# A change to a kernel

A Trainium2 kernel in raw Bass. Each change is traced through the code before it is run; then its result is given, and at the end why.

## The inputs

From the reference program:

~~~python
D_MODEL = 1024
BATCH = 1
SEQ = 512
DEPTH = 1
CHUNK = 64
LEFT_CHUNKS = 8
BAND = (LEFT_CHUNKS + 1) * CHUNK
N_HEADS = 8
HEAD_DIM = 64
D_ATTN = N_HEADS * HEAD_DIM
D_CONV = 512
CONV_K = 31
MAX_REL = 128
D_FF = 2816
FFN_CONV_K = 3
EPS = 1e-6
NEG_INF = -1e30
IN_WIDTHS = (D_ATTN, D_ATTN, D_ATTN, D_CONV, D_CONV, D_MODEL, D_MODEL)
D_IN = D_ATTN * 3 + D_CONV * 2 + D_MODEL * 2
DEPTH_2 = 2
N_MIXERS = 2
PLE_DIM = 256
NEG_BIG = -1e30
A_HEADS = 16
A_KV_HEADS = 4
A_GROUP = A_HEADS // A_KV_HEADS
A_HEAD_DIM = D_MODEL // A_HEADS
A_WIDTH = A_HEADS * A_HEAD_DIM
A_KV_WIDTH = A_KV_HEADS * A_HEAD_DIM
A_IN = A_WIDTH + 2 * A_KV_WIDTH + A_WIDTH
WINDOW = 128
BLOCK = 128
B_HEADS = 16
B_NOPE = 64
B_ROPE = 32
B_VDIM = 64
B_WIDTH = B_HEADS * B_VDIM
Q_LORA = 384
KV_LORA = 256
B_IN = Q_LORA + KV_LORA + B_ROPE + B_WIDTH
ROPE_THETA = 10000.0
Q_BLOCK = 128
N_A = (DEPTH_2 + 1) // 2
N_B = DEPTH_2 // 2
_drawn_inputs = setup_inputs
def setup_inputs(seed=0):
    out = dict(first_inputs(seed))
    for name, value in second_inputs(seed + 1).items():
        if name != "x":
            out[name + "_2"] = value
    return out
def setup_inputs(seed=0):
    import zlib
    import numpy as np
    out = dict(_drawn_inputs(seed))
    spreads = {}
    factors = {'b_ada': 3.992,
     'b_in': 8.0,
     'b_dw_conv': 8.0,
     'b_conv_ln': 8.0,
     'b_conv_o': 8.0,
     'b_dw_ffn': 8.0,
     'norm_g_2': 4.574,
     'a_sink_2': 64.0,
     'b_q_norm_2': 8.0,
     'b_kv_norm_2': 8.0,
     'ple_norm_g_2': 13.875}
    for name, (base, spread) in spreads.items():
        noise = np.random.default_rng([zlib.crc32(name.encode()), seed]).standard_normal(out[name].shape)
        drawn = base * np.exp(spread * noise) if base else spread * noise
        out[name] = __import__('jax').numpy.asarray(drawn.astype(out[name].dtype))
    for name, factor in factors.items():
        out[name] = (out[name] * factor).astype(out[name].dtype)
    return out
~~~

## The kernel

This version passes the check below. Parts that the changes do not touch are left out, as marked.

~~~python
from contextlib import ExitStack
import numpy as np
import concourse.bass as bass
from concourse import mybir
F32 = mybir.dt.float32
F32R = mybir.dt.float32r
ALU = mybir.AluOpType
ACT = mybir.ActivationFunctionType
AX = mybir.AxisListType
P = 128
TOK = 512
D = 1024
KT = D // P
# ... lines 14 to 18 left out
D_CONV = 512
CONV_K = 31
PAD = CONV_K - 1
CT = D_CONV // P
# ... lines 23 to 25 left out
FT = D_FF // P
# ... lines 27 to 35 left out
LOWEST = -3e38
# ... lines 37 to 39 left out
WEIGHT_LEAD = 3
# ... lines 41 to 56 left out
VO = {}
N_VECS = 0
# ... lines 59 to 62 left out
ADA_LATE = [2, 4, 3, 5]
# ... lines 64 to 92 left out
def build(nc, t_x, t_w, t_ada, t_vecs, t_ident, t_rope, t_rope_k, t_rel, t_alibi, t_sink, t_p, out):
    with ExitStack() as ctx:
# ... lines 95 to 97 left out
        def sem(name):
            return ctx.enter_context(nc.semaphore(name))
# ... lines 100 to 102 left out
        a_hi = nc.alloc_sbuf_tensor_at("a_hi", [P, KT, TOK], F32R, offset=a_at)
        a_lo = nc.alloc_sbuf_tensor_at("a_lo", [P, KT, TOK], F32R, offset=a_at + 4 * KT * TOK)
# ... lines 105 to 107 left out
        vecs = sb("vecs", [P, N_VECS])
        ident = sb("ident", [P, P])
        ones = sb("ones", [P, P])
        rope = sb("rope", [P, TOK])
        sink = sb("sink", [P, 2, A_HEADS])
        mod = sb("mod", [P, 6 * KT])
        gvec = sb("gvec", [P, 4 * KT])
        c_act = sb("c_act", [P, 2 * KT])
        rs = sb("rs", [P, 3, TOK])
        sq = sb("sq", [P, 2, TOK])
        tmp = sb("tmp", [P, 2, TOK])
# ... lines 119 to 123 left out
        def at(name, kib, shape, dt=F32):
            size = 4 * int(np.prod(shape[1:]))
            assert kib * 1024 + size <= arena_kib * 1024, name
            return nc.alloc_sbuf_tensor_at(name, shape, dt, offset=slab_at + int(kib * 1024))
        qk_hi, qk_lo = at("qk_hi", 0, [P, 8, TOK], F32R), at("qk_lo", 16, [P, 8, TOK], F32R)
        v_hi, v_lo = at("v_hi", 32, [P, NT, D_ATTN], F32R), at("v_lo", 40, [P, NT, D_ATTN], F32R)
        c_acc = at("c_acc", 48, [P, CT, TOK])
        u_pad = at("u_pad", 56, [P, CT, PAD + TOK])
        rel = at("rel", 65, [P, 2, TOK])
# ... lines 133 to 147 stand in the diff
        c_gate = at("c_gate", 97, [P, TOK])
        c_val, gel = sq[:, 1, :], sq[:, 0, :]
        y_d = at("y_d", 0, [P, KT, TOK])
# ... lines 151 to 177 left out
        kr_r = at("kr_r", 88, [P, TOK])
        ps = ctx.enter_context(nc.psum_tensor("ps", [P, 8, TOK], F32))
        consts_in, x_in, rel_in, sink_in = sem("consts_in"), sem("x_in"), [sem(f"rel_in{i}") for i in range(2)], sem("sink_in")
# ... lines 181 to 187 stand in the diff
        sq_ready, sq_used, stat_free, rs_ready = sem("sq_ready"), sem("sq_used"), sem("stat_free"), sem("rs_ready")
        tmp_w, hi_done = sem("tmp_w"), sem("hi_done")
        lin_done = sem("lin_done")
        dve_step, act_step, conv_step = sem("dve_step"), sem("act_step"), sem("conv_step")
        s_done, s_free, m_ready, e_done = sem("s_done"), sem("s_free"), sem("m_ready"), sem("e_done")
        v_half, r_ready, p_ready, p_ready_act, t_done, pt_hi_done, pt_ready = sem("v_half"), sem("r_ready"), sem("p_ready"), sem("p_ready_act"), sem("t_done"), sem("pt_hi_done"), sem("pt_ready")
        rel_ready = sem("rel_ready")
        h_ready = {n: sem("ready_" + n) for n in (
            "h1", "glu_sig", "glu", "conv", "cs", "rope_k", "qk", "v", "o1_half", "o1", "ln_mean", "cv", "gate_sig", "gate_a", "y", "y_f", "x_mix", "h2",
# ... lines 197 to 199 left out
        R = h_ready
        v_step = sem("v_step")
        def v(name, i=0, n=1):
            return vecs[:, VO[name] + i:VO[name] + i + n]
# ... lines 204 to 210 left out
        for f in range(CT):
# ... lines 212 to 262 left out
        attn1 = Attn(H1, 0, half, lambda h: (qk_hi[half(h), h // 2, :], qk_lo[half(h), h // 2, :]),
# ... lines 264 to 305 left out
        def _(sp):
# ... lines 307 to 317 left out
            for k in range(KT):
                sp.wait_ge(R["fin"], k + 1)
                sp.dma_start(out[:, k, :], x[:, k, :]).then_inc(out_done, 16)
# ... lines 321 to 338 stand in the diff
                if h >= 2:
                    pool.wait_ge(m_ready, NT * (h - 1))
# ... lines 341 to 355 stand in the diff
                if layer == 0:
                    pool.wait_ge(R["x_ffn"], KT)
                    pool.dma_start(rope_k[:, :], t_rope_k).then_inc(R["rope_k"], 16)
# ... lines 359 to 362 left out
                else:
                    for g in range(16):
                        pool.wait_ge(R["q_t"], g + 1)
                        pool.tensor_tensor(q3_f[64:96, :], q3_f[64:96, :], q3_r[64:96, :], ALU.add).then_inc(R["q_r"], 1)
# ... lines 367 to 369 left out
        def _(pe):
# ... lines 371 to 385 left out
            def tiles(name, n, src, ready=None, base=0, kt=KT, per=1, between=None):
                for f in range(n):
                    o = free_bank(LT[name] + f)
                    w = weights(CH[name] + f // per)
                    for k in range(kt):
                        if ready is not None:
                            pe.wait_ge(ready, base + k + 1)
# ... lines 393 to 414 left out
            def square_sum(k, n):
# ... lines 416 to 419 left out
                pe.matmul(ps[:, STAT_BANK, :], ones[:, :], sq[:, q % 2, :], start=(k == 0), stop=(k == n - 1)).then_inc(sq_used, 1)
                squares[0] += 1
            def behind(f):
# ... lines 423 to 429 stand in the diff
                    m = pe.matmul(ps[:, MOD_BANK, j:j + 1], acc[:, P * j:P * j + P], ones[:, 0:1], start=True, stop=True)
                m.then_inc(mod_sum, 1)
            def scores(a, h, t):
# ... lines 433 to 440 left out
            def turn(a, h, t):
# ... lines 442 to 451 left out
                for s in range(b, e):
                    m = pe.transpose(ps[:, T_BANK + n % 2, P * s:P * s + P], a.p[:, n % 4, a.p_at + P * (s - b):a.p_at + P * (s - b) + P], ident[:, :])
# ... lines 454 to 467 left out
            def attention(a, before=None, after=None):
                pe.wait_ge(stat_free, events[0])
                for i in range(NT * a.heads + NT + (a in attn3)):
                    h, t = divmod(i, NT)
                    if h < a.heads:
                        if t == 0 and before is not None:
                            before(h)
                        scores(a, h, t)
                    if 0 <= i - 3 < NT * a.heads:
                        turn(a, *divmod(i - 3, NT))
                    if t % 2 == 1 and h >= 1 and a not in attn3:
                        values(a, h - 1, t // 2)
                    if after is not None:
                        after(h, t)
            A, B = (a_hi, a_lo), (b_hi, b_lo)
            pe.wait_ge(ones_set, 1)
            for k in range(KT):
                square_sum(k, KT)
            mod_group(0, acc_a[:, 0, :])
            mod_group(1, acc_a[:, 1, :])
            tiles("glu", 8, A, R["h1"])
            tiles("qk", 8, A)
            token_tiles(LT["v"], CH["v"], 4, A, D_ATTN, KT, 0)
            pe.wait_ge(R["qk"], 8)
# ... lines 492 to 498 stand in the diff
                    m.then_inc(R["ln_sum"], 1)
                if f == 11:
                    pe.wait_ge(R["ln_mean"], CT)
                    for k in range(CT):
                        square_sum(k, CT)
            tiles("gates", 2 * KT, A, between=conv_norm)
            pe.wait_ge(R["qk"], 8)
            pe.wait_ge(R["v"], NT)
# ... lines 507 to 512 stand in the diff
                    o = free_bank(LT["ac"] + 2 * f + j)
                    for k in range(CT):
                        if j:
# ... lines 516 to 523 stand in the diff
                    mod_group(4 + f // 4, acc_b)
            tiles("mix", KT, (y_hi, y_lo), R["y"], between=behind_mix)
            square_sum(KT - 1, KT)
            for k in range(KT):
                square_sum(k, KT)
            with pe.Fori(0, FT // 2) as i:
                for j in range(4):
# ... lines 531 to 534 left out
                    for k in range(KT):
                        if j == 0:
                            pe.wait_ge(R["h2"], k + 1)
                        m = mm3(ps[:, tile % LIN, :], cols(w, P * k), (a_hi[:, k, :], a_lo[:, k, :]), k == 0, k == KT - 1)
# ... lines 539 to 541 left out
            def down(k, n, slot, start, stop, ready):
                pe.wait_ge(w_lo_done, n)
                pe.wait_ge(R["g"], ready)
                w = w_hi[:, slot, :], w_lo[:, slot, :]
# ... lines 546 to 597 left out
            for hf in range(2):
# ... lines 599 to 625 left out
                queries(0)
                queries(1)
                attention(a, before, after)
            rest("b", A, B, R["o3"])
        @block.scalar
        def _(act):
            tmps, his, sqs, rss, steps, evs = [0], [0], [0], [0], [0], [0]
            def split(n):
                if n >= N_CHUNKS:
                    return
                act.wait_ge(w_land[n % RAW], 16 * (n // RAW + 1))
                if n >= SLOTS:
                    act.wait_ge(*used_at[n - SLOTS])
                act.activation(w_hi[:, n % SLOTS, :], w_raw[:, n % RAW, :], ACT.Copy).then_inc(w_hi_done, 1)
            def hi_of_tmp(dst, n=None):
                act.wait_ge(tmp_w, tmps[0] + 1)
                act.activation(dst, tmp[:, tmps[0] % 2, :] if n is None else tmp[:, tmps[0] % 2, 0:n], ACT.Copy).then_inc(hi_done, 1)
                tmps[0] += 1
            def square(src, s, val):
                if s is not None:
                    act.wait_ge(s, val)
                q = sqs[0]
                if q >= 2:
                    act.wait_ge(sq_used, q - 1)
                act.activation(sq[:, q % 2, :], src, ACT.Square).then_inc(sq_ready, 1)
                sqs[0] += 1
            def rsqrt(n):
                act.wait_ge(sq_used, sqs[0])
                act.activation(rs[:, rss[0] % 3, :], ps[:, STAT_BANK, :], ACT.Ln, bias=EPS, scale=1.0 / n).then_inc(stat_free, 1)
                evs[0] += 1
                act.wait_ge(stat_free, evs[0])
                act.activation(rs[:, rss[0] % 3, :], rs[:, rss[0] % 3, :], ACT.Exp, scale=-0.5).then_inc(rs_ready, 1)
                rss[0] += 1
# ... lines 659 to 674 left out
            def norms(a, n):
# ... lines 676 to 680 left out
                act.activation(p, p, ACT.Copy, scale=col[:, 2, n % 4:n % 4 + 1]).then_inc(p_ready_act, 1)
            def turn_hi(a, h, t):
# ... lines 683 to 689 left out
                act.activation(a.pt[0][:, b:e, P * t:P * t + P],
                               ps[:, T_BANK + n % 2, P * b:P * e].rearrange("p (s q) -> p s q", q=P), ACT.Copy).then_inc(pt_hi_done, 1)
            def attention(a, outs, after=None, first=None):
                late = int(a in attn3)
                for i in range(NT * a.heads + NT + 2 + late):
                    h, t = divmod(i, NT)
                    if first is not None:
                        first(h, t)
                    if 0 <= i - 3 < NT * a.heads:
                        turn_hi(a, *divmod(i - 3, NT))
                    if h < a.heads:
                        exps(a, h, t)
                    if 0 <= i - 1 < NT * a.heads:
                        norms(a, a.n0 + i - 1)
                    if after is not None:
                        after(h, t)
                    if t == 1 + late and h >= 3 and h % 2 == 1:
# ... lines 707 to 719 stand in the diff
                tmps[0] += 1
            for f in range(CT):
                for j in range(2):
                    split(CH["glu"] + 2 * f + j + WEIGHT_LEAD)
                act.wait_ge(lin_done, LT["glu"] + 2 * f + 2)
                if f:
                    act.wait_ge(R["glu"], f)
                act.activation(sig[:, :], ps[:, (LT["glu"] + 2 * f + 1) % LIN, :], ACT.Sigmoid,
                               bias=v("b_in", BI_GB + f)).then_inc(R["glu_sig"], 1)
            for f in range(8):
                split(CH["qk"] + f + WEIGHT_LEAD)
                hi_of_tmp(qk_hi[:, f, :])
            for j in range(4):
                split(CH["v"] + j + WEIGHT_LEAD)
            for t in range(NT):
                act.wait_ge(lin_done, LT["v"] + t + 1)
                act.activation(v_hi[:, t, :], ps[:, (LT["v"] + t) % LIN, :], ACT.Copy).then_inc(hi_done, 1)
            for j in range(2 * KT):
                split(CH["gates"] + j + WEIGHT_LEAD)
                act.wait_ge(lin_done, LT["gates"] + j + 1)
                dst = x[:, j, :] if j < KT else gate_t[:, j - KT, :]
                act.activation(dst, ps[:, (LT["gates"] + j) % LIN, :], ACT.Sigmoid,
                               bias=v("b_in", BI_A + j)).then_inc(R["gate_sig"], 1)
                if j == 11:
                    for k in range(CT):
                        square(c_acc[:, k, :], R["ln_mean"], k + 1)
                    rsqrt(D_CONV)
                if j == 13:
                    for k in range(CT):
# ... lines 749 to 751 left out
                        act.activation(sq[:, k % 2, :], c_acc[:, k, :], ACT.Sigmoid, bias=v("b_ln", k),
                                       scale=v("g_ln", k)).then_inc(R["cn_sig"], 1)
            act.wait_ge(R["gate_sig"], 2 * KT)
            for k in range(KT):
                act.activation(gate_b[:, k, :], gate_t[:, k, :], ACT.Copy).then_inc(R["gate_sig"], 1)
            act.wait_ge(R["gate_sig"], 3 * KT)
            attention(attn1, outs_of(qk_hi))
            for k in range(CT):
                act.activation(cv_hi[:, k, :], c_acc[:, k, :], ACT.Copy).then_inc(hi_done, 1)
            for f in range(KT):
                split(CH["ac"] + f + WEIGHT_LEAD)
                hi_of_tmp(y_hi[:, f, :])
            for k in range(KT):
                split(CH["mix"] + k + WEIGHT_LEAD)
                square(y_f[:, k, :], R["y_f"], k + 1)
            rsqrt(D)
            for k in range(KT):
                square(x[:, k, :], R["x_mix"], k + 1)
            rsqrt(D)
            act.wait_ge(gains, 4)
            for k in range(KT):
                act.wait_ge(tmp_w, tmps[0] + 1)
                act.activation(a_hi[:, k, :], tmp[:, tmps[0] % 2, :], ACT.Identity,
                               bias=mod[:, 3 * KT + k:3 * KT + k + 1]).then_inc(hi_done, 1)
                tmps[0] += 1
# ... lines 777 to 779 left out
            t0 = tmps[0]
            with act.Fori(0, FT // 2) as i:
                for pair in range(2):
                    for j in range(2):
# ... lines 784 to 787 left out
                        act.activation(w_hi[:, n % SLOTS, :], w_raw[:, n % RAW, :], ACT.Copy).then_inc(w_hi_done, 1)
                    act.wait_ge(tmp_w, i * 2 + (t0 + pair))
                    for j, (c, s, b_at, w_at) in enumerate(((c_val, R["u_val"], 0, 0), (c_gate[:, :], R["u_gate"], FT, FT))):
                        bank = (LT["up"] + 2 * pair + j) % LIN
                        act.wait_ge(lin_done, i * 4 + (LT["up"] + 2 * pair + j + 1))
                        act.activation(c, ps[:, bank, :], ACT.Identity,
                                       bias=vecs[:, bass.ds(i * 2 + (VO["b_dwf"] + b_at + pair), 1)],
                                       scale=vecs[:, bass.ds(i * 2 + (VO["w_dwf"] + 2 * 2 * FT + w_at + pair), 1)])
                        act.activation(u_ff[:, 2 * pair + j, U0:U0 + TOK], ps[:, bank, :], ACT.Copy).then_inc(s, 1)
                    act.wait_ge(R["cf_gate"], i * 4 + (2 * pair + 2))
                    act.activation(gel, c_gate[:, :], ACT.Gelu_apprx_tanh).then_inc(R["gel"], 1)
                    act.wait_ge(tmp_w, i * 2 + (t0 + pair + 1))
                    act.activation(g_hi.rearrange("p k n -> p (k n)")[:, bass.ds(i * (2 * TOK) + pair * TOK, TOK)],
                                   tmp[:, (t0 + pair) % 2, :], ACT.Copy).then_inc(hi_done, 1)
# ... lines 802 to 804 left out
            with act.Fori(0, (FT - 6) // 4) as i:
                for j in range(4):
# ... lines 807 to 809 left out
                    act.activation(w_hi[:, n % SLOTS, :], w_raw[:, n % RAW, :], ACT.Copy).then_inc(w_hi_done, 1)
# ... lines 811 to 815 left out
            def scaled_input(hi, gain, k, s, val):
                square(x[:, k, :], s, val)
                act.activation(hi[:, k, :], x[:, k, :], ACT.Identity, scale=v(gain, k)).then_inc(hi_done, 1)
# ... lines 819 to 879 left out
            for hf in range(2):
                a = attn3[hf]
                split(CH[f"b_v{hf}"] + WEIGHT_LEAD)
                for t in range(NT):
                    act.wait_ge(lin_done, LT[f"b_v{hf}"] + t + 1)
                    act.activation(vb_hi[:, t, :], ps[:, (LT[f"b_v{hf}"] + t) % LIN, :], ACT.Copy).then_inc(hi_done, 1)
                def key_hi(h):
# ... lines 887 to 892 left out
                    act.activation(k3_hi[0:64, h % 2, :], src, ACT.Copy).then_inc(hi_done, 1)
                def query_hi(h):
# ... lines 895 to 897 left out
                    act.activation(q3_hi[0:96, h % 2, :], q3_f[0:96, :], ACT.Copy).then_inc(hi_done, 1)
# ... lines 899 to 915 left out
        def _(dve):
            tmps, his, lin, steps, taps, units, rss, evs = [0], [0], [0], [0], [0], [0], [0], [0]
            def split(n):
                if n >= N_CHUNKS:
                    return
                dve.wait_ge(w_hi_done, n + 1)
                dve.tensor_tensor(w_lo[:, n % SLOTS, :], w_raw[:, n % RAW, :], w_hi[:, n % SLOTS, :].bitcast(F32),
                                  ALU.subtract).then_inc(w_lo_done, 1)
            def step(ins):
                steps[0] += 1
                ins.then_inc(dve_step, 1)
                dve.wait_ge(dve_step, steps[0])
            def lo(dst, src, hi, ready):
                his[0] += 1
                dve.wait_ge(hi_done, his[0])
                return dve.tensor_tensor(dst, src, hi.bitcast(F32), ALU.subtract).then_inc(ready, 1)
            def tmp_slot():
                tmps[0] += 1
                return tmp[:, (tmps[0] - 1) % 2, :]
            def lo_of_tmp(dst, hi, ready, n=TOK):
                lo(dst, tmp[:, (tmps[0] - 1) % 2, 0:n], hi, ready)
# ... lines 937 to 939 left out
            def wait_rs():
                rss[0] += 1
                dve.wait_ge(rs_ready, rss[0])
                return rs[:, (rss[0] - 1) % 3, :]
# ... lines 944 to 957 stand in the diff
                    dve.scalar_tensor_tensor(acc, src, c_act[:, k:k + 1], acc, ALU.mult, ALU.add).then_inc(ada_used, 1)
            def mod_group(g):
                grp = (1, 0, *ADA_LATE)[g]
                dve.wait_ge(mod_sum, g + 1)
                dve.tensor_tensor(mod[:, KT * grp:KT * grp + KT], ps[:, MOD_BANK, 0:KT], v("b_ada", KT * grp, KT),
                                  ALU.add).then_inc(mod_ready, 1)
            def gain(i, name, grp, add):
                dve.scalar_tensor_tensor(gvec[:, KT * i:KT * i + KT], mod[:, KT * grp:KT * grp + KT], add, v(name, 0, KT),
                                         ALU.add, ALU.mult).then_inc(gains, 1)
# ... lines 967 to 981 stand in the diff
                b, e = a.spans[t]
                w, c = P * (e - b), n % 4
                s = ps[:, S_BANK + n % 2, 0:w]
# ... lines 985 to 988 left out
                if a is attn1:
# ... lines 990 to 993 left out
                    bias, least, dst = rel[:, h % 2, TOK - w:TOK], -LOWEST, p1[:, c, 0:w]
                else:
# ... lines 996 to 999 left out
                    bias, least, dst = alibi[:, h % 2, off:off + w], sink[:, 1, g:g + 1], minus_s[:, n % 2, 1:1 + w]
# ... lines 1001 to 1004 left out
                dve.tensor_tensor_reduce(dst, s, bias, -1.0, least, ALU.add, ALU.min, col[:, 0, c:c + 1]).then_inc(m_ready, 1)
# ... lines 1006 to 1009 left out
            def norms(a, n):
# ... lines 1011 to 1015 left out
                dve.tensor_scalar(p, p, col[:, 2, n % 4:n % 4 + 1], None, ALU.mult).then_inc(p_ready, 1)
            def turn_lo(a, h, t):
# ... lines 1018 to 1020 left out
                dve.tensor_tensor(a.pt[1][:, b:e, P * t:P * t + P],
                                  ps[:, T_BANK + n % 2, P * b:P * e].rearrange("p (s q) -> p s q", q=P),
                                  a.pt[0][:, b:e, P * t:P * t + P].bitcast(F32), ALU.subtract).then_inc(pt_ready, 1)
            def attention(a, outs, after=None, first=None):
                half_out, pair_lo = outs
                last = NT * a.heads
                late = int(a in attn3)
                for i in range(last + NT + 3 + late):
                    h, t = divmod(i, NT)
                    if first is not None:
                        first(h, t)
                    if h < a.heads:
                        maxima(a, h, t)
                    if 0 <= i - 1 < last:
                        inverse(a, a.n0 + i - 1)
                    if 0 <= i - 3 < last:
                        turn_lo(a, *divmod(i - 3, NT))
                    if 0 <= i - 1 < last:
                        norms(a, a.n0 + i - 1)
                    if t == late and 2 <= h < a.heads + 2:
                        half_out(h - 2)
                    if after is not None:
                        after(h, t)
                    if t == 2 + late and h >= 3 and h % 2 == 1:
                        pair_lo(h - 2)
            def outs_of(a, op, hi, lo_, half_sem, ready, base=0):
                def half_out(h):
                    rows = half(h)
                    m = op(h, rows, tmp[rows, tmps[0] % 2, :], bank(a.lin(h))[rows, :])
                    if h % 2 == 0:
                        m.then_inc(half_sem, 1)
                    else:
                        m.then_inc(tmp_w, 1)
                        tmps[0] += 1
# ... lines 1055 to 1067 stand in the diff
            mod_group(1)
# ... lines 1069 to 1083 stand in the diff
                    split(CH["glu"] + 2 * f + j + WEIGHT_LEAD)
                src = bank(LT["glu"] + 2 * f)
                dve.wait_ge(R["glu_sig"], f + 1)
                dve.scalar_tensor_tensor(u_pad[:, f, PAD:PAD + TOK], src, v("b_in", BI_GA + f), sig[:, :], ALU.add,
                                         ALU.mult).then_inc(R["glu"], 1)
            dve.wait_ge(R["glu"], CT)
            for f in range(8):
                split(CH["qk"] + f + WEIGHT_LEAD)
                src = bank(LT["qk"] + f)
# ... lines 1093 to 1099 stand in the diff
                conv_taps(5)
            for t in range(NT):
                lo(v_lo[:, t, :], bank(LT["v"] + t), v_hi[:, t, :], R["v"])
            def out1(h, rows, dst, src):
                return dve.tensor_scalar(dst, src, vecs[rows, VO["b_in"] + BI_V + h // 2:VO["b_in"] + BI_V + h // 2 + 1], None, ALU.add)
# ... lines 1105 to 1111 stand in the diff
                        dve.scalar_tensor_tensor(c_acc[:, k, :], ps[:, STAT_BANK, :], -1.0 / D_CONV, c_acc[:, k, :], ALU.mult,
                                                 ALU.add).then_inc(R["ln_mean"], 1)
                if j == 13:
                    r = wait_rs()
                    for k in range(CT):
                        dve.tensor_tensor(c_acc[:, k, :], c_acc[:, k, :], r, ALU.mult).then_inc(R["cn"], 1)
                    for k in range(CT):
                        dve.wait_ge(R["cn_sig"], k + 1)
                        dve.tensor_scalar(c_acc[:, k, :], c_acc[:, k, :], v("g_ln", k), v("b_ln", k), ALU.mult, ALU.add).then_inc(R["cn"], 1)
                        dve.wait_ge(R["cn"], CT + k + 1)
                        dve.tensor_tensor(c_acc[:, k, :], c_acc[:, k, :], sq[:, k % 2, :], ALU.mult).then_inc(R["cs"], 1)
# ... lines 1123 to 1133 stand in the diff
                slot = tmp_slot()
# ... lines 1135 to 1142 stand in the diff
                mod_unit()
                dve.tensor_copy(y_f[:, k, :], bank(LT["mix"] + k)).then_inc(R["y_f"], 1)
                if k % 4 == 3:
                    mod_group(4 + k // 4)
# ... lines 1147 to 1150 left out
            def residual(y, order, i, ready):
                r = wait_rs()
                dve.wait_ge(gains, 4)
                before = steps[0]
                for k in range(KT + 1):
                    if k < KT:
                        dve.scalar_tensor_tensor(y[:, k, :], y[:, k, :], gvec[:, KT * i + k:KT * i + k + 1], r, ALU.mult,
                                                 ALU.mult).then_inc(dve_step, 1)
                    if k:
                        dve.wait_ge(dve_step, before + k)
                        dve.tensor_tensor(x[:, k - 1, :], x[:, k - 1, :], y[:, k - 1, :], ALU.add).then_inc(ready, 1)
                steps[0] += KT
            dve.wait_ge(R["y_f"], KT)
# ... lines 1164 to 1171 stand in the diff
                    for j in range(2):
                        n = CH["up"] + 2 * pair + j + WEIGHT_LEAD
                        dve.wait_ge(w_hi_done, i * 4 + (n + 1))
                        dve.tensor_tensor(w_lo[:, n % SLOTS, :], w_raw[:, n % RAW, :], w_hi[:, n % SLOTS, :].bitcast(F32),
                                          ALU.subtract).then_inc(w_lo_done, 1)
                    for tap in (1, 0):
                        for j, (c, s, u_s, w_at) in enumerate(((c_val, R["cf_val"], R["u_val"], 0), (c_gate[:, :], R["cf_gate"], R["u_gate"], FT))):
# ... lines 1179 to 1182 left out
                            dve.scalar_tensor_tensor(c, u_ff[:, 2 * pair + j, tap:tap + TOK],
                                                     vecs[:, bass.ds(i * 2 + (VO["w_dwf"] + tap * 2 * FT + w_at + pair), 1)],
                                                     c, ALU.mult, ALU.add).then_inc(s, 1)
                    dve.wait_ge(R["gel"], i * 2 + (pair + 1))
                    dve.wait_ge(R["cf_val"], i * 4 + (2 * pair + 2))
                    slot = (t0 + pair) % 2
                    dve.tensor_tensor(tmp[:, slot, :], gel, c_val, ALU.mult).then_inc(tmp_w, 1)
                    dve.wait_ge(hi_done, i * 2 + (h0 + pair + 1))
                    at_k = bass.ds(i * (2 * TOK) + pair * TOK, TOK)
                    dve.tensor_tensor(g_lo.rearrange("p k n -> p (k n)")[:, at_k], tmp[:, slot, :],
                                      g_hi.rearrange("p k n -> p (k n)")[:, at_k].bitcast(F32), ALU.subtract).then_inc(R["g"], 1)
            tmps[0] += FT
# ... lines 1195 to 1197 left out
            with dve.Fori(0, (FT - 6) // 4) as i:
                for j in range(4):
                    n = CH["down"] + 3 + j + WEIGHT_LEAD
                    dve.wait_ge(w_hi_done, i * 4 + (n + 1))
                    dve.tensor_tensor(w_lo[:, n % SLOTS, :], w_raw[:, n % RAW, :], w_hi[:, n % SLOTS, :].bitcast(F32),
                                      ALU.subtract).then_inc(w_lo_done, 1)
# ... lines 1204 to 1209 left out
            def scaled_lo(lo_, hi, gain_, k, s, val, ready):
                his[0] += 1
                dve.wait_ge(s, val)
                dve.wait_ge(hi_done, his[0])
                dve.scalar_tensor_tensor(lo_[:, k, :], x[:, k, :], v(gain_, k), hi[:, k, :].bitcast(F32), ALU.mult,
                                         ALU.subtract).then_inc(ready, 1)
# ... lines 1216 to 1219 left out
            for f in range(KT):
                split(CH["a_q"] + f + WEIGHT_LEAD)
                src = bank(LT["a_q"] + f)
                slot = tmp_slot()
                dve.scalar_tensor_tensor(slot, src, HD ** -0.5, r, ALU.mult, ALU.mult).then_inc(tmp_w, 1)
                lo_of_tmp(b_lo[:, f, :], b_hi[:, f, :], R["q_a"])
            for f in range(2):
                split(CH["a_k"] + f + WEIGHT_LEAD)
                src = bank(LT["a_k"] + f)
                slot = tmp_slot()
                dve.tensor_tensor(slot, src, r, ALU.mult).then_inc(tmp_w, 1)
                lo_of_tmp(ka_lo[:, f, :], ka_hi[:, f, :], R["k_a"])
            def silu_tiles(name, z, sg, t_sem, sig_sem, ready):
# ... lines 1233 to 1244 left out
            for t in range(NT):
                src = bank(LT["a_v"] + t)
                slot = tmp_slot()
# ... lines 1248 to 1295 left out
            for part, (n0_, n_, name, hi, lo_) in enumerate(((0, QT, "q_norm", cq_hi, cq_lo), (QT, KVT, "kv_norm", ck_hi, ck_lo))):
                r2 = wait_rs()
                for k in range(n_):
                    slot = tmp_slot()
# ... lines 1300 to 1404 left out
def _constants():
# ... lines 1406 to 1408 left out
    rope = np.ones((P, TOK), np.float32)
# ... lines 1410 to 1414 left out
    return np.eye(P, dtype=np.float32), rope * np.float32((B_NOPE + B_ROPE) ** -0.5), rope, alibi
def kernel(**inputs):
# ... lines 1417 to 1419 left out
    ident, rope, rope_k, alibi = _constants()
# ... lines 1421 to 1447 left out
~~~

## The check

Each version is built for the chip and then run in the instruction-level simulator with its race detector on. The run must end, and the outputs must be finite and agree with the reference within bounds. A version can fail by a data race, a semaphore race, a deadlock, NaN or inf, wrong values, a read of memory that it has not written, or a refusal by the build. The simulator fills memory that was never written with NaN and refuses most reads of bytes that still belong to an earlier tile.

## Change 1, to the kernel above

~~~diff
--- before.py
+++ after.py
@@ -133,15 +133,17 @@
         p1 = at("p1", 69, [P, 4, TOK])
         pt1_hi, pt1_lo = at("pt1_hi", 77, [P, NT, TOK], F32R), at("pt1_lo", 85, [P, NT, TOK], F32R)
         ada_a = at("ada_a", 69, [P, 6, D])
-        ada_b = at("ada_b", 92, [P, 2, D])
+        ada_b = [at(f"ada_b{i}", kib, [P, D]) for i, kib in enumerate((92, 8, 12, 28, 96, 48))]
+        ada_p = at("ada_p", 96, [P, D])
         acc_a = at("acc_a", 48, [P, 2, D])
         acc_b = at("acc_b", 56, [P, D])
+        acc_p = at("acc_p", 60, [P, D])
         sig = at("sig", 93, [P, TOK])
         cv_hi, cv_lo = at("cv_hi", 32, [P, CT, TOK], F32R), at("cv_lo", 40, [P, CT, TOK], F32R)
         gate_t = at("gate_t", 77, [P, KT, TOK])
         gprod = at("gprod", 24, [P, 2, TOK])
         y_hi, y_lo = at("y_hi", 60, [P, KT, TOK], F32R), at("y_lo", 76, [P, KT, TOK], F32R)
-        y_f = at("y_f", 0, [P, KT, TOK])
+        y_f = at("y_f", 32, [P, KT, TOK])
         g_hi, g_lo = at("g_hi", 0, [P, FT, TOK], F32R), at("g_lo", 44, [P, FT, TOK], F32R)
         U0 = FFN_K - 1
         u_ff = at("u_ff", 88, [P, 4, U0 + TOK])
@@ -181,7 +183,8 @@
         alibi_in, p_in, out_done = [sem(f"alibi_in{i}") for i in range(2)], sem("p_in"), sem("out_done")
         w_land = [sem(f"w_land{i}") for i in range(RAW)]
         w_hi_done, w_lo_done, down_step = sem("w_hi_done"), sem("w_lo_done"), sem("down_step")
-        ada_land = [sem(f"ada_land{i}") for i in range(8)]
+        ada_land = [sem(f"ada_land{i}") for i in range(12)]
+        ada_p_land, ada_p_used, vecs_in, conv_step_p = sem("ada_p_land"), sem("ada_p_used"), sem("vecs_in"), sem("conv_step_p")
         ada_used = sem("ada_used")
         sig_c, c_ready, mod_sum, mod_ready, gains = sem("sig_c"), sem("c_ready"), sem("mod_sum"), sem("mod_ready"), sem("gains")
         ones_set, margins = sem("ones_set"), sem("margins")
@@ -321,18 +324,29 @@
             sp.wait_ge(out_done, 16 * KT)
         @block.gpsimd
         def _(pool):
-            pool.dma_start(vecs[:, :], t_vecs).then_inc(consts_in, 16)
-            pool.dma_start(x[:, :, :], t_x).then_inc(x_in, 16)
-            pool.dma_start(ident[:, :], t_ident).then_inc(consts_in, 16)
-            pool.dma_start(rope[:, :], t_rope).then_inc(consts_in, 16)
-            pool.memset(ones[:, :], 1.0).then_inc(ones_set, 1)
+            pool.dma_start(vecs[:, :], t_vecs).then_inc(vecs_in, 16)
             for u in range(16):
+                if u == 4:
+                    pool.dma_start(x[:, :, :], t_x).then_inc(x_in, 16)
+                    pool.memset(ones[:, :], 1.0).then_inc(ones_set, 1)
                 if u >= 6:
                     pool.wait_ge(ada_used, u - 5)
                 pool.dma_start(ada_a[:, u % 6, :], t_ada[(1, 0)[u // 8], u % 8]).then_inc(ada_land[u % 6], 16)
+            pool.dma_start(ident[:, :], t_ident).then_inc(consts_in, 16)
+            pool.dma_start(rope[:, :], t_rope).then_inc(consts_in, 16)
             pool.dma_start(sink[:, 0, :], t_sink.to_broadcast([P, A_HEADS])).then_inc(sink_in, 16)
             pool.wait_ge(mod_ready, 2)
             pool.memset(u_pad[:, :, 0:PAD], 0.0).then_inc(margins, 1)
+            pool.dma_start(ada_p[:, :], t_ada[ADA_LATE[0], 0]).then_inc(ada_p_land, 16)
+            f = CT - 1
+            pool.wait_ge(R["glu"], CT)
+            for k in range(CONV_K):
+                src, w = u_pad[:, f, k:k + TOK], v("w_dw", k * CT + f)
+                if k == 0:
+                    pool.tensor_scalar(c_acc[:, f, :], src, w, v("b_dw", f), ALU.mult, ALU.add).then_inc(conv_step_p, 1)
+                else:
+                    pool.wait_ge(conv_step_p, k)
+                    pool.scalar_tensor_tensor(c_acc[:, f, :], src, w, c_acc[:, f, :], ALU.mult, ALU.add).then_inc(conv_step_p, 1)
             for h in range(H1):
                 if h == 0:
                     pool.wait_ge(R["qk"], 8)
@@ -341,15 +355,28 @@
                 pool.dma_start(rel[:, h % 2, :], t_rel[h]).then_inc(rel_in[h % 2], 16)
                 pool.wait_ge(rel_in[h % 2], 16 * (h // 2 + 1))
                 pool.memset(rel[0:CHUNK, h % 2, TOK - CHUNK:TOK], MASKED).then_inc(rel_ready, 1)
-            for u in range(32):
-                if u < 2:
+                pool.wait_ge(ada_p_land, 16 * (h + 1))
+                if h == 0:
+                    pool.wait_ge(conv_step, CONV_K * (CT - 1))
+                    pool.tensor_scalar(acc_p[:, :], ada_p[:, :], c_act[:, 0:1], None, ALU.mult).then_inc(ada_p_used, 1)
+                else:
+                    pool.scalar_tensor_tensor(acc_p[:, :], ada_p[:, :], c_act[:, h:h + 1], acc_p[:, :], ALU.mult, ALU.add
+                                              ).then_inc(ada_p_used, 1)
+                pool.wait_ge(ada_p_used, h + 1)
+                if h + 1 < KT:
+                    pool.dma_start(ada_p[:, :], t_ada[ADA_LATE[0], h + 1]).then_inc(ada_p_land, 16)
+            n_late = len(ada_b)
+            for u in range(24):
+                if u == 0:
                     pool.wait_ge(lin_done, LT["o1"] + H1)
-                else:
-                    pool.wait_ge(ada_used, 16 + u - 1)
-                pool.dma_start(ada_b[:, u % 2, :], t_ada[ADA_LATE[u // 8], u % 8]).then_inc(ada_land[6 + u % 2], 16)
+                if u == 5:
+                    pool.wait_ge(R["cv"], CT)
+                if u >= n_late:
+                    pool.wait_ge(ada_used, 16 + u - n_late + 1)
+                pool.dma_start(ada_b[u % n_late][:, :], t_ada[ADA_LATE[1 + u // 8], u % 8]).then_inc(ada_land[6 + u % n_late], 16)
             pool.wait_ge(R["y"], KT)
             pool.dma_start(x[:, :, :], t_x).then_inc(x_in, 16)
-            pool.wait_ge(ada_used, 48)
+            pool.wait_ge(ada_used, 40)
             pool.wait_ge(R["y_f"], KT)
             pool.memset(u_ff[:, :, 0:U0], 0.0).then_inc(margins, 1)
             for layer in range(2):
@@ -423,7 +450,10 @@
                 if f:
                     square_sum(f - 1, KT)
             def mod_group(g, acc):
-                pe.wait_ge(ada_used, 8 * (g + 1))
+                if g == 2:
+                    pe.wait_ge(ada_p_used, KT)
+                else:
+                    pe.wait_ge(ada_used, KT * (g + (g < 2)))
                 if g:
                     pe.wait_ge(mod_ready, g)
                 for j in range(KT):
@@ -492,7 +522,8 @@
             pe.wait_ge(R["v"], NT)
             def conv_norm(f):
                 if f == 9:
-                    pe.wait_ge(conv_step, CONV_K * CT)
+                    pe.wait_ge(conv_step, CONV_K * (CT - 1))
+                    pe.wait_ge(conv_step_p, CONV_K)
                     pe.wait_ge(stat_free, events[0])
                     for k in range(CT):
                         m = pe.matmul(ps[:, STAT_BANK, :], ones[:, :], c_acc[:, k, :], start=(k == 0), stop=(k == CT - 1))
@@ -507,6 +538,7 @@
             attention(attn1)
             pe.wait_ge(pt_ready, n1)
             pe.wait_ge(R["o1"], H1 // 2)
+            mod_group(2, acc_p)
             for f in range(KT):
                 w = weights(CH["ac"] + f)
                 for j, src in enumerate(((qk_hi, qk_lo), (cv_hi, cv_lo))):
@@ -516,8 +548,7 @@
                             pe.wait_ge(R["cv"], k + 1)
                         m = mm3(o, cols(w, P * (CT * j + k)), (src[0][:, k, :], src[1][:, k, :]), k == 0, k == CT - 1)
                     m.then_inc(lin_done, 1)
-                if f % 4 == 3:
-                    mod_group(2 + f // 4, acc_b)
+            mod_group(3, acc_b)
             def behind_mix(f):
                 behind(f)
                 if f % 4 == 3:
@@ -707,13 +738,14 @@
                         outs(h // 2 - 1)
             def outs_of(bufs):
                 return lambda i: hi_of_tmp(bufs[:, i, :])
-            for n in range(WEIGHT_LEAD):
+            act.wait_ge(vecs_in, 16)
+            act.activation(c_act[:, KT:2 * KT], v("c", 0, KT), ACT.Sigmoid).then_inc(sig_c, 1)
+            for n in range(WEIGHT_LEAD - 1):
                 split(n)
-            act.wait_ge(consts_in, 48)
-            act.activation(c_act[:, KT:2 * KT], v("c", 0, KT), ACT.Sigmoid).then_inc(sig_c, 1)
             for k in range(KT):
                 square(x[:, k, :], x_in, 16)
             rsqrt(D)
+            split(WEIGHT_LEAD - 1)
             for k in range(KT):
                 act.wait_ge(tmp_w, tmps[0] + 1)
                 act.activation(a_hi[:, k, :], tmp[:, tmps[0] % 2, :], ACT.Identity, bias=mod[:, k:k + 1]).then_inc(hi_done, 1)
@@ -944,14 +976,15 @@
             def mod_unit():
                 u = units[0]
                 units[0] += 1
-                slot, turn = (u % 6, u // 6) if u < 16 else (6 + u % 2, (u - 16) // 2)
-                src = ada_a[:, u % 6, :] if u < 16 else ada_b[:, u % 2, :]
+                late = u - 16
+                slot, turn = (u % 6, u // 6) if late < 0 else (6 + late % len(ada_b), late // len(ada_b))
+                src = ada_a[:, u % 6, :] if late < 0 else ada_b[late % len(ada_b)][:, :]
                 acc = acc_a[:, u // 8, :] if u < 16 else acc_b[:, :]
                 dve.wait_ge(ada_land[slot], 16 * (turn + 1))
                 k = u % 8
                 if k == 0:
                     if u >= 24:
-                        dve.wait_ge(mod_sum, u // 8)
+                        dve.wait_ge(mod_sum, u // 8 + 1)
                     dve.tensor_scalar(acc, src, c_act[:, 0:1], None, ALU.mult).then_inc(ada_used, 1)
                 else:
                     dve.wait_ge(ada_used, u)
@@ -967,15 +1000,15 @@
             def conv_taps(n):
                 for _ in range(n):
                     i = taps[0]
-                    if i == CONV_K * CT:
+                    if i == CONV_K * (CT - 1):
                         return
                     taps[0] += 1
-                    k, f = divmod(i, CT)
+                    k, f = divmod(i, CT - 1)
                     src, w = u_pad[:, f, k:k + TOK], v("w_dw", k * CT + f)
                     if k == 0:
                         dve.tensor_scalar(c_acc[:, f, :], src, w, v("b_dw", f), ALU.mult, ALU.add).then_inc(conv_step, 1)
                     else:
-                        dve.wait_ge(conv_step, i - CT + 1)
+                        dve.wait_ge(conv_step, i - CT + 2)
                         dve.scalar_tensor_tensor(c_acc[:, f, :], src, w, c_acc[:, f, :], ALU.mult, ALU.add).then_inc(conv_step, 1)
             def maxima(a, h, t):
                 n = a.n0 + NT * h + t
@@ -1055,13 +1088,13 @@
                 def pair_lo(h):
                     lo_of_tmp(lo_[:, base + h // 2, :], hi[:, base + h // 2, :], ready)
                 return half_out, pair_lo
-            for n in range(WEIGHT_LEAD):
-                split(n)
-            dve.wait_ge(consts_in, 48)
+            dve.wait_ge(vecs_in, 16)
             dve.wait_ge(sig_c, 1)
             step(dve.tensor_tensor(c_act[:, 0:KT], v("c", 0, KT), c_act[:, KT:2 * KT], ALU.mult))
             for u in range(16):
                 mod_unit()
+                if u in (0, 2, 15):
+                    split((0, 2, 15).index(u))
             mod_group(0)
             dve.wait_ge(mod_ready, 1)
             gain(0, "g_pre_mix", 1, 1.0)
@@ -1069,15 +1102,19 @@
             r = wait_rs()
             dve.wait_ge(gains, 1)
             dve.wait_ge(mod_ready, 2)
-            def modulated(k, r, i, grp, ready):
-                slot = tmp_slot()
-                dve.scalar_tensor_tensor(slot, x[:, k, :], gvec[:, KT * i + k:KT * i + k + 1], r, ALU.mult, ALU.mult).then_inc(tmp_w, 1)
-                his[0] += 1
-                dve.wait_ge(hi_done, his[0])
-                dve.scalar_tensor_tensor(a_lo[:, k, :], slot, mod[:, KT * grp + k:KT * grp + k + 1], a_hi[:, k, :].bitcast(F32),
-                                         ALU.add, ALU.subtract).then_inc(ready, 1)
-            for k in range(KT):
-                modulated(k, r, 0, 0, R["h1"])
+            def modulated(r, i, grp, ready):
+                for k in range(KT + 1):
+                    if k < KT:
+                        dve.scalar_tensor_tensor(tmp_slot(), x[:, k, :], gvec[:, KT * i + k:KT * i + k + 1], r, ALU.mult,
+                                                 ALU.mult).then_inc(tmp_w, 1)
+                    if k:
+                        his[0] += 1
+                        dve.wait_ge(hi_done, his[0])
+                        dve.scalar_tensor_tensor(a_lo[:, k - 1, :], tmp[:, (tmps[0] - (2 if k < KT else 1)) % 2, :],
+                                                 mod[:, KT * grp + k - 1:KT * grp + k], a_hi[:, k - 1, :].bitcast(F32),
+                                                 ALU.add, ALU.subtract).then_inc(ready, 1)
+            modulated(r, 0, 0, R["h1"])
+            dve.wait_ge(consts_in, 32)
             dve.wait_ge(margins, 1)
             for f in range(CT):
                 for j in range(2):
@@ -1093,7 +1130,7 @@
                 slot = tmp_slot()
                 scale = HD ** -0.5 if f < 4 else 1.0
                 dve.tensor_scalar(slot, src, v("b_in", f), scale, ALU.add, ALU.mult).then_inc(tmp_w, 1)
-                conv_taps(5)
+                conv_taps(4)
                 lo_of_tmp(qk_lo[:, f, :], qk_hi[:, f, :], R["qk"])
             for j in range(4):
                 split(CH["v"] + j + WEIGHT_LEAD)
@@ -1105,7 +1142,7 @@
             for j in range(2 * KT):
                 split(CH["gates"] + j + WEIGHT_LEAD)
                 if j < 10:
-                    conv_taps(7)
+                    conv_taps(5)
                 if j == 10:
                     dve.wait_ge(R["ln_sum"], 1)
                     for k in range(CT):
@@ -1123,11 +1160,11 @@
             attention(attn1, outs_of(attn1, out1, qk_hi, qk_lo, R["o1_half"], R["o1"]))
             for k in range(CT):
                 lo(cv_lo[:, k, :], c_acc[:, k, :], cv_hi[:, k, :], R["cv"])
+            mod_group(2)
             for f in range(KT):
                 split(CH["ac"] + f + WEIGHT_LEAD)
                 t0 = LT["ac"] + 2 * f
                 dve.tensor_tensor(gprod[:, 0, :], bank(t0), x[:, f, :], ALU.mult).then_inc(R["gate_a"], 1)
-                mod_unit()
                 dve.scalar_tensor_tensor(gprod[:, 1, :], bank(t0 + 1), v("b_conv_o", f), gate_b[:, f, :], ALU.add,
                                          ALU.mult).then_inc(R["gate_a"], 1)
                 mod_unit()
@@ -1135,8 +1172,7 @@
                 dve.wait_ge(R["gate_a"], 2 * f + 2)
                 dve.tensor_tensor(slot, gprod[:, 0, :], gprod[:, 1, :], ALU.add).then_inc(tmp_w, 1)
                 lo_of_tmp(y_lo[:, f, :], y_hi[:, f, :], R["y"])
-                if f % 4 == 3:
-                    mod_group(2 + f // 4)
+            mod_group(3)
             for k in range(KT):
                 split(CH["mix"] + k + WEIGHT_LEAD)
                 mod_unit()
@@ -1164,8 +1200,7 @@
             dve.wait_ge(x_in, 32)
             residual(y_f, range(KT), 1, R["x_mix"])
             r = wait_rs()
-            for k in range(KT):
-                modulated(k, r, 2, 3, R["h2"])
+            modulated(r, 2, 3, R["h2"])
             t0, h0 = tmps[0], his[0]
             with dve.Fori(0, FT // 2) as i:
                 for pair in range(2):
~~~

### Trace

1. Hunks in order.
 - Arena: `ada_b` becomes six 4 KiB slots at 92, 8, 12, 28, 96, 48. `ada_p` is at 96, `acc_p` at 60, and `y_f` moves from 0 to 32.
 - Semaphores: `ada_land` grows to 12. `ada_p_land`, `ada_p_used`, `vecs_in` and `conv_step_p` are new.
 - Pool: load order changes. Pool takes convolution channel tile f=3, and ADA group `ADA_LATE[0]` during the head loop. The late loop drops to 24 units.
 - PE: `mod_group` waits, the `conv_norm` wait, group 2 before the `ac` loop and group 3 after it.
 - ACT: `sig_c` first, and `split(2)` after `rsqrt`.
 - DVE: `mod_unit` slots, `conv_taps` over three tiles, start order, pipelined `modulated`, tap counts, moved groups.

2. Start-up. ACT waits `vecs_in` 16 and gives `sig_c`. DVE waits both, then `step` writes `c_act`. DVE `split(0)` and `split(1)` need ACT's first two splits, which need only weights. Does `split(2)` after u=15 close a cycle? ACT gives it after `rsqrt`, which needs eight PE square sums, `x_in` and `ones_set`. Pool issues both at u=4, before its first `ada_used` wait at u=6. No cycle.

3. `consts_in` now totals 32 (`ident`, `rope`), and DVE waits for 32 before GLU. PE transposes in attention use `ident`. They follow probabilities that depend on Q/K tiles produced by DVE after that wait, so the load is ordered. Both printed waits for 48 are replaced; any in omitted lines cannot be judged.

4. `modulated`. k=0 writes a slot s. k=1 writes the other, then the `a_lo[0]` operation reads `(tmps-2)%2` = s after `hi_done`. k=2 rewrites s after ACT's read was waited for and after DVE's own read in its FIFO. At k=8 no slot is taken and `(tmps-1)%2` is tile 7's slot. There are eight `his` and eight `tmps` increments as before. DVE's read of its own `tmp` is ordered through ACT's `tmp_w` wait and `hi_done`.

5. DVE taps now total 31*3 = 93. Calls give 8*4 = 32, then the four V passes with `conv_taps(5)` give 20, then ten gate passes give 50, in all 102, and the guard stops at 93. Index 3 is k=1, f=0 and waits `i - CT + 2` = 1, its own tap 0. Index 92 waits 90, which covers index 89, the same tile. PE waits 93 and `conv_step_p` 31 before `ln_sum`. DVE has issued all 93 by gate 8, before its `ln_sum` wait at gate 10.

6. Pool convolution. It reads `u_pad[:, 3]` after `R["glu"]` 4. Its own margin memset is ordered too, because DVE waited `margins` 1 before GLU. `vecs` and `c_act` are ordered through `mod_ready` 2. `c_acc[3]` is 54 to 56 KiB, inside `acc_a[1]` (52 to 56), whose PE reads precede `mod_sum` 2 and hence `mod_ready` 2. Each tap waits for the preceding one. All operands are SBUF, so Pool's PSUM ban is not touched. `scalar_tensor_tensor` on Pool has no earlier printed use, and the Trainium skill does not say whether it is refused, so some build risk stays.

7. `acc_p`, 60 to 64 KiB. A `u_pad` row is 542*4 = 2168 bytes, so f=3 starts at 62.35 and ends at 64.47 KiB. The h=0 write waits `conv_step` 93 for DVE's reads. Does it wait for Pool's tap 30? There is no `conv_step_p` 31 wait. The Trainium skill's GPSIMD page says each core starts instruction N+1 when its share of N is done, on its own 16 partitions. Tap 30 and the `acc_p` write use the same partitions on the same core, so the overwrite follows the read. The hazard that page warns of needs another core's partitions.

8. `ada_p`, 96 to 100 KiB. `ada_a` ends at 93 and `sig` at 95. Old `ada_b` covered 92 to 100 while `gate_b` was live, so `gate_b` is clear of it; other omitted buffers cannot be totalled. The load for h waits `ada_p_land` 16(h+1), one transfer in flight. The operation signals `ada_p_used` h+1, waited before the next load. Eight loads and eight uses match.

9. Does the head loop deadlock? h=0 needs `conv_step` 93 and a DMA, both independent of attention. h>=2 waits `m_ready` 4(h-1), which needs `rel` only up to head h-2. That is already supplied.

10. Late slots. The first load waits `lin_done` for all eight heads, so K tiles 4 to 7 (8 to 16 and 24 to 32 KiB) have no readers left. Outputs use tiles 0 to 3 only. Slot 4 reuses `ada_p` after `ada_p_used` 8. Slot 5 (48 to 52) overlaps `c_acc[0:2]`, whose ACT and DVE reads end with `R["cv"]` 4. `gprod` ends at 28, where slot 3 starts. For u=6 the reuse wait is 17, exactly unit 16. For u=23 it is 34.

11. Unit counts: 16 early, 8 in `ac`, and two per `mix` tile (printed on adjoining lines), in all 40. u=16 takes `ada_land[6]`, turn 0; u=39 is late 23, slot 11, turn 3, wait 64, its fourth load. PE group waits are 8, 16, (`ada_p_used` 8), 24, 32, 40. u=24 waits `mod_sum` 4 before reusing `acc_b`, and u=32 waits 5. Both follow DVE's own group waits.

12. Moved group 2. PE waits `pt_ready` n1 and `R["o1"]`, so attention's PSUM readers are done even if `MOD_BANK` neighbours them. `acc_p` overlaps `y_hi[0:2]`. ACT writes `y_hi[0]` only after DVE's `tmp_w`, which follows DVE `mod_group(2)` and its `mod_sum` 3 wait, so PE has finished reading. PE group 3 waits `ada_used` 24 and `mod_ready` 3; both arrive without PE's later work.

13. `y_f`, 32 to 48 KiB, covers `cv_hi` and `cv_lo`. DVE copies into it from a `mix` bank, whose matmuls follow every `ac` matmul in PE order. `g_hi` (0 to 44) starts after `x_mix` 8, past the residual's reads. The `u_ff` memset (88 to 96) waits `ada_used` 40 and `R["y_f"]` 8, which frees slot 0 and `y_lo`.

14. Weighing. No printed line gives a race, cycle or stale read. The riskiest new access is `acc_p` over `u_pad` and later under `y_hi`. It is closed by `pool.wait_ge(conv_step, CONV_K * (CT - 1))` with Pool's per-core order, and by `dve.wait_ge(mod_sum, g + 1)`. The residual doubts are Pool's `scalar_tensor_tensor` at build and the omitted buffers. The forecast is a pass.

Verdict before the run: it passes the check (chance of passing: 77 in 100).

### Result

The version was refused by the build.

~~~text
ValueError: I-214: Engine Pool is invalid for TensorScalarPtr instruction. Must be DVE. A scalar_tensor_tensor runs only on the Vector engine (DVE), and the compiler refuses the program. Use nc.vector.scalar_tensor_tensor
  line 1479, in kernel: build(nc, *args)
  line 325, in build: @block.gpsimd
  line 349, in _: pool.scalar_tensor_tensor(c_acc[:, f, :], src, w, c_acc[:, f, :], ALU.mult, ALU.add).then_inc(conv_step_p, 1)
~~~

## Trying a fix

The message points at line 349, the convolution tap for `k >= 1`: `pool.scalar_tensor_tensor(c_acc[:, f, :], ...)`. That operation is built only for the Vector engine, so no ordering of events matters. The `k == 0` tap, a `pool.tensor_scalar` with per-partition operands, is emitted first and was not refused. Step 6 left this as a build risk without deciding it. The change moved both accumulations to Pool, and the `acc_p` update for `h >= 1` carries the same slip, which this stop hides. A repair can form each product with `tensor_scalar` and add it with `tensor_tensor`, both already used on Pool, with waits between the halves. Calling the Vector engine instead would undo the division of work. The tap product needs 2 KiB: `p1` at 69 KiB is idle then. The ADA product can stay in `ada_p`.

~~~diff
--- before.py
+++ after.py
@@ -346,6 +346,8 @@
                     pool.tensor_scalar(c_acc[:, f, :], src, w, v("b_dw", f), ALU.mult, ALU.add).then_inc(conv_step_p, 1)
                 else:
-                    pool.wait_ge(conv_step_p, k)
-                    pool.scalar_tensor_tensor(c_acc[:, f, :], src, w, c_acc[:, f, :], ALU.mult, ALU.add).then_inc(conv_step_p, 1)
+                    pool.wait_ge(conv_step_p, 2 * k - 1)
+                    pool.tensor_scalar(p1[:, 0, :], src, w, None, ALU.mult).then_inc(conv_step_p, 1)
+                    pool.wait_ge(conv_step_p, 2 * k)
+                    pool.tensor_tensor(c_acc[:, f, :], c_acc[:, f, :], p1[:, 0, :], ALU.add).then_inc(conv_step_p, 1)
             for h in range(H1):
                 if h == 0:
@@ -361,7 +363,8 @@
                     pool.tensor_scalar(acc_p[:, :], ada_p[:, :], c_act[:, 0:1], None, ALU.mult).then_inc(ada_p_used, 1)
                 else:
-                    pool.scalar_tensor_tensor(acc_p[:, :], ada_p[:, :], c_act[:, h:h + 1], acc_p[:, :], ALU.mult, ALU.add
-                                              ).then_inc(ada_p_used, 1)
-                pool.wait_ge(ada_p_used, h + 1)
+                    pool.tensor_scalar(ada_p[:, :], ada_p[:, :], c_act[:, h:h + 1], None, ALU.mult).then_inc(ada_p_used, 1)
+                    pool.wait_ge(ada_p_used, 2 * h)
+                    pool.tensor_tensor(acc_p[:, :], acc_p[:, :], ada_p[:, :], ALU.add).then_inc(ada_p_used, 1)
+                pool.wait_ge(ada_p_used, 2 * h + 1)
                 if h + 1 < KT:
                     pool.dma_start(ada_p[:, :], t_ada[ADA_LATE[0], h + 1]).then_inc(ada_p_land, 16)
@@ -452,5 +455,5 @@
             def mod_group(g, acc):
                 if g == 2:
-                    pe.wait_ge(ada_p_used, KT)
+                    pe.wait_ge(ada_p_used, 2 * KT - 1)
                 else:
                     pe.wait_ge(ada_used, KT * (g + (g < 2)))
@@ -524,5 +527,5 @@
                 if f == 9:
                     pe.wait_ge(conv_step, CONV_K * (CT - 1))
-                    pe.wait_ge(conv_step_p, CONV_K)
+                    pe.wait_ge(conv_step_p, 2 * CONV_K - 1)
                     pe.wait_ge(stat_free, events[0])
                     for k in range(CT):
~~~

No `scalar_tensor_tensor` is left on Pool. The counts become 61 for `conv_step_p` and 15 for `ada_p_used`, and both PE waits follow them. The scratch starts after `mod_ready` 2 frees `ada_a`, and ends before `ln_sum`, which DVE awaits before attention writes `p1`. The wait for 60 also puts the last `u_pad` read before `acc_p`. Left-out buffers near 96 KiB and faults hidden by the early refusal remain the risk. Chance of passing: 80 in 100.

The patched version failed with a data race.

~~~text
RaceCondition: Single-core race (core 0)
WRITE(tmp) without proper synchronization with prior op READ(tmp) which is DVE instruction #26, but this WRITE is only synchronized with DVE instructions through #24.
Prior Instruction I-10079 : DVE TensorScalarPtr wait:S[hi_done]>=1 out=[dt.float32r@a_lo_50_set:[[4096, 128], [1, 512]]] in=[dt.float32@tmp_set:[[1024, 128], [1, 512]], dt.float32@mod_set:[[48, 128], [1, 1]], dt.float32@a_hi_49_set:[[4096, 128], [1, 512]]] op0=AluOpType.add reverse0=False op1=AluOpType.subtract reverse1=False apply_transpose=False is_tensor_scalar_addr=False is_scalar_tensor_tensor=True is_tensor_tensor_scan=False negate_second_output=False  update:S[ready_h1]++1
[cut]
~~~

### A second try, on top of the first

The Pool refusal is gone; a second fault, hidden by that early stop, now shows in the new `modulated`. The named prior read, with `S[hi_done]>=1` and `S[ready_h1]++1`, is the `a_lo[0]` operation. The new order is write `tmp` k=0, write k=1, read k=0 (instruction #26), then write k=2 into the slot just read. The only wait before that read is `hi_done` 1, which proves just the k=0 write, the #24 of the message. The old loop waited `hi_done` k+2 before write k+2, and that tied in the intervening `tmp` write behind read k. Pipelining removed that, so step 4's reliance on DVE's own FIFO was wrong. Write k needs completion of read k-2, which raises `ready` to k-1. Waiting there cures both calls, `h1` and `h2`. The message is cut.

~~~diff
--- before.py
+++ after.py
@@ -1109,4 +1109,6 @@
                 for k in range(KT + 1):
                     if k < KT:
+                        if k >= 2:
+                            dve.wait_ge(ready, k - 1)
                         dve.scalar_tensor_tensor(tmp_slot(), x[:, k, :], gvec[:, KT * i + k:KT * i + k + 1], r, ALU.mult,
                                                  ALU.mult).then_inc(tmp_w, 1)
~~~

Before write k, DVE has already issued k-1 reads that raise `ready`, and each needs only an earlier `tmp` write and ACT's copy, so the wait cannot lock up. No count changes, and both semaphores start at zero, as PE's k+1 wait on `h2` shows. ACT's read of the slot is already covered by `hi_done`. The later `tmp` writes follow matmuls that need all eight tiles. Pool's new sums and left-out buffers have not been run to the end. Chance of passing: 80 in 100.

The patched version passed the check.

The last run confirms that Pool's split sums build and that the wait on `ready` ends the race; the patched version was not run on a chip. The patch cures both faults and keeps the change. No run shows whether a chip would have met the race. The patch adds order: write k now waits for read k-2 to complete, and the single `p1` slot makes each tap product wait for the previous sum. "The only wait before that read is `hi_done` 1" is false: `rs_ready`, `gains` and `mod_ready` are waited earlier, though none of them covers a `tmp` write of this loop.

## Why change 1 failed

The build decides the first fault: the fused operation belongs to DVE, whatever memory its operands use. Before the change, each printed use was a `dve.scalar_tensor_tensor`.

The race detector decides the second. Program order on DVE does not count as synchronization, so a write there needs a wait or an explicit drain that covers the last read of its bytes. Before the change, the wait for ACT's next copy stood between that read and the rewrite.

On a chip. The build refuses this version, so no program exists and nothing reaches a chip.

The trace in hindsight. Step 6 quoted the right instruction and then let it go. It wrote that `scalar_tensor_tensor` on Pool "has no earlier printed use" and that "some build risk stays", yet the final step kept a pass. It treated legality as a small residue after checking only that the operands lay in SBUF. Printed Pool compute in the passing kernel is limited to `memset` and `tensor_tensor`, so the opcode had to be checked. A missing earlier use does not decide it: `pool.tensor_scalar` has none either, and it builds. Step 8 passed the second site without asking about the opcode.

Step 4 rests the rewrite of a `tmp` slot at k=2 on DVE's own FIFO. The run of the first try contradicts that as far as the check goes: it reported exactly this rewrite as a race. Asking which wait covers the completion of the `a_lo[0]` operation would have found none. The patched version supplies it with `dve.wait_ge(ready, k - 1)`. So step 14's "No printed line gives a race" fails too.

Step 7, and step 14 with it, close the `acc_p` write over `u_pad` with Pool's own order, which is the same kind of argument. Change 1 has no wait there that covers tap 30's read. The first try adds it with the wait for `conv_step_p` 60, so no run tested the write without that wait.

Step 8 misnames one wait: `ada_p_land` 16(h+1) is waited by the Pool operation for h, while the load for h+1 follows the wait for `ada_p_used` h+1. The tap and unit counts in steps 5, 10 and 11 recount correctly.

To carry over. When a change moves work to another engine, check each instruction kind for that engine before tracing its semaphores. `scalar_tensor_tensor` belongs to DVE only, so on Pool it ends the build, even with every operand in SBUF. When a change pipelines a loop on DVE, find for each reused slot the wait or explicit drain that covers its last read, directly or through another engine's wait; DVE's own program order does not satisfy the check.
